# A change to a kernel

A Trainium2 kernel in raw Bass. Each change is traced through the code before it is run; then its result is given, and at the end why.

## The inputs

From the reference program:

~~~python
D_MODEL = 1024
BATCH = 1
SEQ = 1024
DEPTH = 1
HEAD_DIM = 64
GDN_HEADS = 6
GDN_DIM = GDN_HEADS * HEAD_DIM
GDN_CONV = 4
GDN_CHUNK = 64
NSA_HEADS = 6
NSA_KV_HEADS = 2
NSA_GROUP = NSA_HEADS // NSA_KV_HEADS
NSA_DIM = NSA_HEADS * HEAD_DIM
NSA_KV_DIM = NSA_KV_HEADS * HEAD_DIM
CMP_STRIDE = 16
CMP_LEN = 2 * CMP_STRIDE
SEL_BLOCK = 64
SEL_TOPK = 8
WINDOW = 512
Q_BLOCK = 128
CONV_CH = 256
CONV_WIDTH = 31
MIX_DIM = GDN_DIM + NSA_DIM + CONV_CH
D_FF = 2816
FFN_CONV = 3
ROPE_THETA = 10000.0
EPS = 1e-6
NEG = -1e30
FORCE = 1e4
SPLIT_SIZES = (GDN_DIM, GDN_DIM, GDN_DIM, GDN_DIM, GDN_HEADS, GDN_HEADS,
               NSA_DIM, NSA_KV_DIM, NSA_KV_DIM, NSA_KV_DIM, NSA_KV_DIM, NSA_KV_DIM, NSA_KV_DIM,
               3 * NSA_HEADS, 2 * CONV_CH)
IN_DIM = sum(SPLIT_SIZES)
kernel_name = "hybrid_gdn_nsa_conformer_block"
_drawn_inputs = setup_inputs
def setup_inputs(seed: int = 0) -> dict:
    key = jax.random.key(seed)
    ks = jax.random.split(key, 26)
    f32 = jnp.float32
    nrm = lambda k, shape, sc: jax.random.normal(k, shape, f32) * sc
    gain = lambda k, n: 1.0 + 0.05 * jax.random.normal(k, (DEPTH, n), f32)
    dt = jnp.exp(jax.random.uniform(ks[10], (DEPTH, GDN_HEADS), f32, math.log(1e-3), math.log(1e-1)))
    return {
        "x": jax.random.normal(ks[0], (BATCH, SEQ, D_MODEL), f32),
        "positions": (jnp.arange(SEQ, dtype=jnp.int32)[None, :]
                      + jax.random.randint(ks[1], (BATCH, 1), 0, SEQ, dtype=jnp.int32)),
        "norm_mix_pre": gain(ks[2], D_MODEL),
        "norm_mix_post": gain(ks[3], D_MODEL),
        "norm_ffn_pre": gain(ks[4], D_MODEL),
        "norm_ffn_post": gain(ks[5], D_MODEL),
        "w_in": nrm(ks[6], (DEPTH, D_MODEL, IN_DIM), D_MODEL ** -0.5),
        "w_out": nrm(ks[7], (DEPTH, MIX_DIM, D_MODEL), MIX_DIM ** -0.5),
        "gdn_conv_w": nrm(ks[8], (DEPTH, GDN_CONV, 3 * GDN_DIM), GDN_CONV ** -0.5),
        "gdn_a_log": jnp.log(jax.random.uniform(ks[9], (DEPTH, GDN_HEADS), f32, 1.0, 16.0)),
        "gdn_dt_bias": dt + jnp.log(-jnp.expm1(-dt)),
        "gdn_norm_g": gain(ks[11], HEAD_DIM),
        "nsa_cmp_wk": nrm(ks[12], (DEPTH, CMP_LEN, HEAD_DIM, HEAD_DIM), (CMP_LEN * HEAD_DIM) ** -0.5),
        "nsa_cmp_wv": nrm(ks[13], (DEPTH, CMP_LEN, HEAD_DIM, HEAD_DIM), (CMP_LEN * HEAD_DIM) ** -0.5),
        "nsa_cmp_pe_k": nrm(ks[14], (DEPTH, CMP_LEN, HEAD_DIM), 0.02),
        "nsa_cmp_pe_v": nrm(ks[15], (DEPTH, CMP_LEN, HEAD_DIM), 0.02),
        "cc_dw_w": nrm(ks[16], (DEPTH, CONV_WIDTH, CONV_CH), CONV_WIDTH ** -0.5),
        "cc_dw_b": nrm(ks[17], (DEPTH, CONV_CH), 0.02),
        "cc_ln_g": gain(ks[18], CONV_CH),
        "cc_ln_b": nrm(ks[19], (DEPTH, CONV_CH), 0.02),
        "ffn_w_up": nrm(ks[20], (DEPTH, D_MODEL, 2 * D_FF), D_MODEL ** -0.5),
        "ffn_conv_w": nrm(ks[21], (DEPTH, FFN_CONV, 2 * D_FF), FFN_CONV ** -0.5),
        "ffn_w_down": nrm(ks[22], (DEPTH, D_FF, D_MODEL), D_FF ** -0.5),
    }
def setup_inputs(seed=0):
    import zlib
    import numpy as np
    out = dict(_drawn_inputs(seed))
    spreads = {}
    factors = {'nsa_cmp_pe_k': 22.322, 'nsa_cmp_pe_v': 4.584, 'cc_dw_b': 3.027, 'cc_ln_b': 5.28}
    for name, (base, spread) in spreads.items():
        noise = np.random.default_rng([zlib.crc32(name.encode()), seed]).standard_normal(out[name].shape)
        drawn = base * np.exp(spread * noise) if base else spread * noise
        out[name] = __import__('jax').numpy.asarray(drawn.astype(out[name].dtype))
    for name, factor in factors.items():
        out[name] = (out[name] * factor).astype(out[name].dtype)
    return out
~~~

## The kernel

This version passes the check below. Parts that the changes do not touch are left out, as marked.

~~~python
import math
from contextlib import ExitStack
import numpy as np
import concourse.bass as bass
from concourse import mybir
F32 = mybir.dt.float32
BF16 = mybir.dt.bfloat16
I32 = mybir.dt.int32
F32R = mybir.dt.float32r
ACT = mybir.ActivationFunctionType
ALU = mybir.AluOpType
AX = mybir.AxisListType
P = 128
S = 1024
D = 1024
NT = S // P
KD = D // P
HD = 64
GH = 6
GDIM = GH * HD
CH = 64
NH = 6
KV = 2
# ... lines 24 to 33 left out
DFF = 2816
NF = DFF // P
# ... lines 36 to 62 left out
    def view(self, at, shape, dtype=F32):
        words = int(np.prod(shape)) // (2 if dtype == BF16 else 1)
        v = self.arena[:, at:at + words]
        if dtype != F32:
            v = v.bitcast(dtype)
        if len(shape) > 1:
            names = " ".join(f"d{i}" for i in range(len(shape)))
            v = v.rearrange(f"p ({names}) -> p {names}", **{f"d{i}": n for i, n in enumerate(shape)})
        return v
# ... lines 72 to 78 left out
        self.sem, self.n = sem, 0
# ... lines 80 to 85 left out
SPLIT_W = 1.0 / 64
def inv_freq():
    return (1.0 / (np.float32(THETA) ** (np.arange(0, HD, 2, dtype=np.float32) / np.float32(HD)))).astype(np.float32)
PC_GMIX, PC_GFFN, PC_GCONV, PC_CCW, PC_CCB, PC_LNG, PC_LNB, PC_GNG = 0, 8, 16, 52, 114, 116, 118, 120
# ... lines 90 to 112 left out
    for t, kind, kv in GROUPS:
# ... lines 114 to 125 left out
    at, places, after = 0, [], []
# ... lines 127 to 161 left out
    "vccocwcccwcmpppmwwopp"
)
_next = {name: iter(steps) for name, steps in THREADS.items()}
# ... lines 165 to 170 stand in the diff
    "qkv_st": ("prow_in", 224),
    "qk_in0": ("pos_in", 64),
# ... lines 173 to 188 left out
    "up_hi": ("w_hi", 36),
    "up_tap": ("tm_act", 16),
    "up_silu": ("cu_out", 4),
# ... lines 192 to 198 stand in the diff
    "v_hn": ("v_hn", 0),
    "wo_lv": ("conv_done", 9),
    "wo_used": ("b_dm", 16),
    "up_c1": ("rot_mul", 16),
    "up_conv": ("up_conv", 0),
    "f_y": ("cc_ag", 8),
    "wo_lo": ("w_lo", 28),
    "x1": ("h_lo", 8),
# ... lines 207 to 213 stand in the diff
    "xr_in0": ("x_in0", 32),
    "xr_in1": ("x_in1", 32),
    "xr_in2": ("gmix_in", 16),
    "up_st0": ("x_in2", 32),
# ... lines 218 to 222 left out
    "dn_st3": ("w_st3", 64),
    "x1r0": ("x_in0", 80),
# ... lines 225 to 232 stand in the diff
        def sem(name):
            if name not in sem_names:
                sem_names[name] = ctx.enter_context(nc.semaphore(name))
            return sem_names[name]
        def late(name, value=0):
            early, base = LATE[name]
            return sem(early), base + value
        arena_at = -(-nc.sbuf_base // 32) * 32
        arena = ctx.enter_context(nc.sbuf_tensor("arena", [P, 53200], F32))
        R = Regions(arena)
# ... lines 243 to 245 left out
        def rounded(name, at, shape):
            return shaped(nc.alloc_sbuf_tensor_at(name, [P, math.prod(shape)], F32R, offset=arena_at + 4 * at), shape)
        def plain(name, at, shape):
            return shaped(nc.alloc_sbuf_tensor_at(name, [P, math.prod(shape)], F32, offset=arena_at + 4 * at), shape)
        psum = ctx.enter_context(nc.psum_tensor("psum", [P, 8, 512], F32))
# ... lines 251 to 444 left out
        wo_q = [rounded(f"wo_q{c}", w + 1024, [D]) for c, w in enumerate(wo_at)]
        wo_st = [R.view(w, [D]) for w in (48224, 49248)]
        x1 = [R.view(20480 + 1024 * c, [D]) for c in range(2)]
        xr = [R.view(w, [D]) for w in (22528, 23552, 28672)]
# ... lines 449 to 456 stand in the diff
        up_at = (*slot_at[:3], 8192, 12288)
        up_slot = lambda u: 3 + u if u < 2 else u % 3
        up_st = [R.view(w, [KD, P]) for w in up_at]
# ... lines 460 to 481 stand in the diff
        conf_ps = psum[:, 4:8, :].rearrange("p a b -> p (a b)")
        block = ctx.enter_context(nc.Block())
# ... lines 484 to 539 left out
        for t, kind, _ in GROUPS:
# ... lines 541 to 558 left out
            sp.wait_ge(sem("w_lo"), 26)
            compress_load(sp, "nsa_cmp_wk", wck, "wck_in")
            sp.wait_ge(*late("qkv_st", 16 * 9))
            sp.wait_ge(sem("w_lo"), len(PIECES))
# ... lines 563 to 716 left out
        def mixer_act(act):
            flat = lambda x: x.rearrange("p h d -> p (h d)")
            def I0():
# ... lines 720 to 722 left out
                for c in range(2):
                    for par, rows in enumerate((LO, HI)):
                        src = psum[rows, 2, 128 + 64 * c:176 + 64 * c].rearrange("p (t h e) -> p t h e", t=NT, e=2)[:, :, :, par]
# ... lines 726 to 746 left out
                act.wait_ge(sem("g_ss"), t + 1)
                act.activation(rs, ss, ACT.Ln, bias=eps_c).then_inc(sem("g_ln"), 1)
                act.wait_ge(sem("g_ln"), t + 1)
                act.activation(rs, rs, ACT.Exp, scale=-0.5).then_inc(sem("g_rs"), 1)
# ... lines 751 to 770 left out
                    act.wait_ge(sem("c_ss"), t)
# ... lines 772 to 776 left out
                act.wait_ge(sem("c_ss"), t + 1)
# ... lines 778 to 838 left out
        def mixer_dve(v):
# ... lines 840 to 859 left out
                v.tensor_reduce(ss, sq, AX.X, ALU.add).then_inc(sem("g_ss"), 1)
            def A1n(t):
                v.wait_ge(sem("g_rs"), t + 1)
# ... lines 863 to 912 left out
                v.tensor_reduce(ss2, sq2, AX.X, ALU.add).then_inc(sem("c_ss"), 1)
# ... lines 914 to 929 left out
            def Nc1(t):
                v.wait_ge(sem("n_cm"), t + 1)
                ps = heads(psum[:, 4, 0:GDIM])
# ... lines 933 to 998 left out
        def mixer_pe(pe):
# ... lines 1000 to 1065 left out
            def per_chunk(out, lhs, rhs, start=True):
                for h in range(GH):
                    for rows in (LO, HI):
                        ins = pe.matmul(out[rows, h * CH:(h + 1) * CH], lhs[rows, h], rhs[rows, h], start=start, stop=True,
                                        skip_group_check=True)
# ... lines 1071 to 1132 left out
            def B3(t, c):
# ... lines 1134 to 1136 left out
                for h in range(GH):
                    ins = pe.matmul(psum[O_AT[c], 2, h * CH:(h + 1) * CH], QTc[t % 2][rows, h], vn[rows, h], start=False, stop=True,
                                    skip_group_check=True)
# ... lines 1140 to 1152 left out
                pe.wait_ge(sem("q_lo"), t + 1)
# ... lines 1154 to 1320 left out
        def wout_act(act):
# ... lines 1322 to 1336 left out
            def H(t):
                act.wait_ge(*late("v_tp", t + 1))
# ... lines 1339 to 1343 left out
        def wout_dve(v):
            def W1(t):
# ... lines 1346 to 1348 left out
                if t >= 2:
                    v.wait_ge(sem(f"x1_st{t % 2}"), 16 * (t // 2))
# ... lines 1351 to 1360 left out
            def H(t):
                v.wait_ge(*late("v_hi", t + 1))
                v.scalar_tensor_tensor(out=h2_of(h2_q, t), in0=h2_of(h2_p, t), scalar=1.0 - 1.0 / SPLIT_W,
                                       in1=tq_ps(t), op0=ALU.mult, op1=ALU.add).then_inc(late("v_lo")[0], 1)
            wrun(dict(P=W1, N=WN, H=H, S=lambda t: mix_split_lo(v, t)))
        def up_products(pe, u, halves, ks=range(KD)):
            j, g = divmod(u, 2)
# ... lines 1368 to 1374 stand in the diff
            def turn(t):
                pe.wait_ge(*late("v_hn", t + 1))
                if t and t < NT - 1:
                    pe.wait_ge(*late("v_lo", t))
                for k in range(KD):
                    ins = pe.transpose(tq_ps(t)[:, k // HT, k % HT], hn2[t % 3][:, k * P:(k + 1) * P], ident)
                ins.then_inc(late("v_tp")[0], 1)
            def up_begin(u, ks=range(KD)):
                if ks[0] == 0:
                    if u == 0:
                        pe.wait_ge(*late("v_lo", HT))
                    pe.wait_ge(*late("up_lo", u + 1))
# ... lines 1387 to 1410 left out
            up_begin(2, range(HT, KD))
        NU = 2 * NF
        def up_load(sp, u):
# ... lines 1414 to 1423 stand in the diff
                act.wait_ge(*late("up_mm", u - 2))
            act.activation(up_p[up_slot(u)], up_st[up_slot(u)], ACT.Copy, scale=1.0 - SPLIT_W).then_inc(late("up_hi")[0], 1)
        def up_split_lo(pool, u):
            pool.wait_ge(*late("up_hi", u + 1))
            pool.tensor_tensor(up_q[up_slot(u)], up_st[up_slot(u)], up_p[up_slot(u)], ALU.subtract).then_inc(late("up_lo")[0], 1)
        def tap(n, u):
# ... lines 1430 to 1490 stand in the diff
            if k == NF - 1:
                act.wait_ge(*late("dn_t", HT * m + HT))
            else:
                act.wait_ge(*late("dn_mm", (NF - 1) * m + k + 1))
        def dn_split_hi(act, kk):
# ... lines 1496 to 1518 stand in the diff
            v.scalar_tensor_tensor(out=ap_q[kk % 4], in0=ap_p[kk % 4], scalar=1.0 - 1.0 / SPLIT_W, in1=act_rows(kk),
                                   op0=ALU.mult, op1=ALU.add).then_inc(late("ap_lo")[0], 1)
        def down_load(sp, kk):
# ... lines 1522 to 1533 stand in the diff
            def stores(m):
                for t in range(HT * m, HT * m + HT):
                    for c in range(2 if t == NT - 1 else 1):
# ... lines 1537 to 1546 stand in the diff
                if kk == NF + 11:
                    stores(0)
                if kk == NF + 15:
                    sp.wait_ge(sem("stored"), 16 * HT)
# ... lines 1551 to 1553 left out
        def down_act(act):
            act.preload_act_table_set("natural_log_exp_and_others")
            def norm(t):
                act.wait_ge(*late("dn_t", t + 1))
                act.activation(junk2, dn_ps[t % HT], ACT.Square, accum_out=wss[:, t:t + 1]).then_inc(late("f_sq")[0], 1)
                act.wait_ge(*late("f_sq", t + 1))
                act.activation(wrs[:, t:t + 1], wss[:, t:t + 1], ACT.Ln, bias=eps_w, scale=1.0 / D).then_inc(late("f_ln")[0], 1)
                act.wait_ge(*late("f_ln", t + 1))
                act.activation(wrs[:, t:t + 1], wrs[:, t:t + 1], ACT.Exp, scale=-0.5).then_inc(late("f_rs")[0], 1)
# ... lines 1563 to 1570 left out
        def down_dve(v):
            def finish(t):
# ... lines 1573 to 1575 left out
                if t >= HT:
                    v.wait_ge(sem("fin_v"), t - HT + 1)
# ... lines 1578 to 1605 left out
        def down_pe(pe):
# ... lines 1607 to 1619 left out
            for m in range(2):
                k0 = NF * m
                tiles = range(HT * m, HT * m + HT)
                for part in (tiles[:HT - 1], tiles[HT - 1:]):
                    for k in range(2):
                        ready(k0 + k)
# ... lines 1626 to 1633 stand in the diff
                own_k = 4 if m else 2
                for k in range(2, NF - own_k):
                    ready(k0 + k)
# ... lines 1637 to 1646 left out
        def piece_load(sp, n):
            kind, c = PIECES[n]
            st, _ = piece(n)
            if 3 <= n < 22:
                sp.wait_ge(sem("w_lo"), n - 2)
            elif n == 23:
                sp.wait_ge(sem("w_lo"), 23)
            elif n == 24:
                sp.wait_ge(sem("w_lo"), 24)
# ... lines 1656 to 1659 left out
            elif n == 27:
                sp.wait_ge(sem("w_lo"), 25)
# ... lines 1662 to 1665 left out
                    sp.wait_ge(sem("w_hi"), n)
# ... lines 1667 to 1687 left out
                    act.wait_ge(sem("w_lo"), 22)
# ... lines 1689 to 1696 left out
            act.activation(p, st, ACT.Copy, scale=1.0 - SPLIT_W).then_inc(sem("w_hi"), 1)
        def split_lo(pool, n):
            st, (p, q) = piece(n)
            pool.wait_ge(sem("w_hi"), n + 1)
            pool.tensor_tensor(q, st, p, ALU.subtract).then_inc(sem("w_lo"), 1)
# ... lines 1702 to 1710 left out
        def silu(act, c):
            act.wait_ge(sem("conv_done"), c + 1)
            act.activation(y_qkv[c % 3], y_qkv[c % 3], ACT.Silu).then_inc(sem("qkv_ready"), 1)
            if c:
                qkv_store(act, c - 1)
# ... lines 1716 to 1718 left out
        def k_hi(act, t):
# ... lines 1720 to 1723 left out
                .then_inc(sem("k_hi"), 1)
        def k_lo(v, t):
            v.wait_ge(sem("k_hi"), t + 1)
            v.scalar_tensor_tensor(out=ks[t % 2][:, :, 1], in0=ks[t % 2][:, :, 0], scalar=1.0 - 1.0 / SPLIT_W,
                                   in1=kr[t % 2].rearrange("p w (k d) -> p (w k) d", k=KV), op0=ALU.mult, op1=ALU.add)\
                .then_inc(sem("k_lo"), 1)
        def q_hi(act, t):
            act.wait_ge(sem("rot"), 2 * NT + 2 * t + 2)
            act.activation(qs[t][:, :, 0], qtmp[t % 2], ACT.Copy, scale=1.0 - SPLIT_W).then_inc(sem("q_hi"), 1)
        def q_lo(pool, t):
            pool.wait_ge(sem("q_hi"), t + 1)
            pool.tensor_tensor(qs[t][:, :, 1], qtmp[t % 2], qs[t][:, :, 0], ALU.subtract).then_inc(sem("q_lo"), 1)
# ... lines 1736 to 1751 left out
            pe.wait_ge(sem("k_lo"), t + 1)
# ... lines 1753 to 1819 left out
                    pool.wait_ge(sem("w_lo"), AFTER_CM[i][-1] + 1)
# ... lines 1821 to 1825 left out
                    pool.wait_ge(sem("k_lo"), t - 1)
# ... lines 1827 to 1839 left out
                    pool.wait_ge(sem("q_lo"), t - 1)
# ... lines 1841 to 1855 left out
        def _(act):
# ... lines 1857 to 1876 left out
            for i in range(U_KC):
                ps = cm_ps[i % 2]
# ... lines 1879 to 1884 left out
                elif i < U_Z:
# ... lines 1886 to 1889 left out
                    act.activation(y_qkv[c % 3], ps, ACT.Copy,
                                   scale=pcol[:, PC_GCONV + 27 + c:PC_GCONV + 28 + c]).then_inc(sem("tap0"), 1)
# ... lines 1892 to 1899 left out
            for t in range(NT):
                act.wait_ge(sem("tm_done"), t + 1)
                act.activation(val[:, t], tm_bank("KV", t).rearrange("p (w c) -> p w c", w=4)[:, 1:4:2, :], ACT.Copy,
                               scale=1.0 / SPLIT_W).then_inc(sem("tm_act"), 1)
# ... lines 1904 to 1909 left out
            for t in range(NT):
                act.wait_ge(sem("tm_done"), NT + t + 1)
                ps = tm_bank("Q", t)
# ... lines 1913 to 1942 left out
        def _(v):
# ... lines 1944 to 2004 left out
            for i in range(U_KC):
# ... lines 2006 to 2009 left out
                elif U_CONV <= i < U_Z:
                    c = i - U_CONV
                    y, ps = y_qkv[c % 3], cm_ps[i % 2]
# ... lines 2013 to 2021 left out
                            ins.then_inc(sem("conv_done"), 1)
# ... lines 2023 to 2029 left out
            for n in range(2 * NT):
                b, t = divmod(n, NT)
                s = t % 2
                ps = tm_bank(("KV", "Q")[b], t)
# ... lines 2034 to 2037 left out
                    v.wait_ge(sem("k_lo"), NT)
# ... lines 2039 to 2087 left out
        def _(pe):
# ... lines 2089 to 2091 left out
                pe.wait_ge(sem("w_lo"), PIECES.index((kind, c)) + 1)
# ... lines 2093 to 2095 left out
                    pe.wait_ge(sem("conv_done") if i - 2 < U_Z else sem("z_out"), i - 1 - (U_CONV if i - 2 < U_Z else U_Z))
# ... lines 2097 to 2128 left out
            for n, (name, t) in enumerate(TM_STEPS):
# ... lines 2130 to 2136 left out
                for k in range(KD):
                    if t == 0 and k % 2 == 0:
                        pe.wait_ge(sem("w_lo"), 1 + max(PIECES.index((name.lower(), c)) for c in range(k // 2 + 1)))
# ... lines 2140 to 2154 left out
def kernel(**inputs):
# ... lines 2156 to 2159 left out
    for name in INPUTS:
        v = np.ascontiguousarray(inputs[name])
        arrays["in_" + name] = v
        a[name] = nc.dram_tensor("in_" + name, v.shape, mybir.dt.from_np(v.dtype), kind="ExternalInput").ap()
    inv = inv_freq().reshape(1, HD // 2)
    arrays["inv_freq"] = inv
    a["inv"] = nc.dram_tensor("inv_freq", inv.shape, F32, kind="ExternalInput").ap()
# ... lines 2167 to 2172 stand in the diff
~~~

## The check

Each version is built for the chip and then run in the instruction-level simulator with its race detector on. The run must end, and the outputs must be finite and agree with the reference within bounds. A version can fail by a data race, a semaphore race, a deadlock, NaN or inf, wrong values, a read of memory that it has not written, or a refusal by the build. The simulator fills memory that was never written with NaN and refuses most reads of bytes that still belong to an earlier tile. The race detector takes semaphore waits and drains, with what follows from them, as order. Queue order serves between TensorE's matmuls and transposes, except in the row-tile case below; on another engine it does not order a compute instruction's write after an earlier compute instruction's read, whatever the distance. It also counts as data races, when nothing orders them, two engines on one PSUM bank and 32-partition quadrant, reads included; two matmuls from different row tiles of one tiling mode into one bank and quadrant; and two Pool instructions in which different Q7 cores both read or both write the same 16 partitions, the cores being counted from each operand's start partition. A wait on an engine's compute instruction covers its earlier compute instructions. Most reads of SBUF or PSUM bytes last written under another tensor's name are refused, padding included.

## Change 1, to the kernel above

~~~diff
--- before.py
+++ after.py
@@ -165,6 +165,12 @@
 MIX = [next(_next[name]) for name in ORDER]
 assert not any(list(left) for left in _next.values())
 HT = NT // 2
+CLASSIC = 3
+MULTS = [(1, CLASSIC)]
+for _j in range(CLASSIC, NF):
+    MULTS += [(i, _j) for i in (5, 6, 2, 7)] + [(1, _j + 1)] * (_j + 1 < NF) + [(i, _j) for i in (4, 3)]
+PRODUCTS = len(MULTS)
+RING = 5
 LATE = {
     "n_cv": ("prow_zeroed", 1),
     "n_ou": ("pos_zeroed", 1),
@@ -192,7 +198,7 @@
     "f_sq": ("ssq", 24),
     "f_ln": ("rms", 16),
     "f_rs": ("tap0", 17),
-    "dn_hi": ("w_hi", 80),
+    "dn_hi": ("w_hi", 36 + 2 * CLASSIC + PRODUCTS),
     "ap_hi": ("rope_tab", 2),
     "ap_lo": ("rot", 40),
     "w_y": ("h_scaled", 8),
@@ -207,7 +213,7 @@
     "v_lo": ("rot", 32),
     "up_lo": ("w_lo", 33),
     "up_prod": ("ident_ready", 2),
-    "dn_lo": ("w_lo", 77),
+    "dn_lo": ("w_lo", 33 + 2 * CLASSIC + PRODUCTS),
     "fin": ("h_lo", 16),
     "wo_st0": ("w_st0", 160),
     "wo_st1": ("w_st1", 112),
@@ -225,8 +231,19 @@
     "x1r1": ("x_in1", 80),
     "x1r2": ("gpost_in", 32),
     "x1r3": ("gp_in", 32),
+    "sw_st0": ("x_in2", 64),
+    "sw_st1": ("x_in3", 64),
+    "t_f": ("k_lo", 8),
+    "t_pool": ("q_lo", 8),
+    "t_hi": ("k_hi", 8),
+    "t_lo": ("q_hi", 8),
+    "s_add": ("g_ss", 8),
+    "c_cp": ("g_rs", 8),
+    "c_add": ("c_ss", 8),
+    "act_st0": ("wck_in", 32),
+    "act_st1": ("wcv_in", 32),
 }
-def build(nc, a, out, scratch, qkv_mid):
+def build(nc, a, out, scratch, qkv_mid, act_mid):
     ctx = ExitStack()
     with ctx:
         sem_names = {}
@@ -449,8 +466,8 @@
         hn2 = xr
         gpost_mix = R.view(32768, [D])
         gffn = R.view(33792, [D])
-        h2_p = rounded("h2_p", 34816, [KD, S])
-        h2_q = rounded("h2_q", 43008, [KD, S])
+        h2_p = rounded("h2_p", 34816, [2, KD, S // 2])
+        h2_q = rounded("h2_q", 43008, [2, KD, S // 2])
         wss, wrs = stat_a[:, 0:2 * NT], stat_b[:, 0:2 * NT]
         act_f = [R.view(w, [S]) for w in [*range(0, 15360, S), *range(20480, 28672, S)]][:NF]
         slot_at = (28672, 31744, 15360, 34816)
@@ -460,22 +477,44 @@
         up_p = [rounded(f"up_p{c}", w + 1024, [KD, P]) for c, w in enumerate(up_at)]
         up_q = [rounded(f"up_q{c}", w + 2048, [KD, P]) for c, w in enumerate(up_at)]
         y_up = [R.view(18432 + 1024 * c, [S]) for c in range(2)]
-        dn_slot = (2, 0, 1, 3)
+        dn_slot = (0, 1, 3, 2)
         dn_st = [R.view(slot_at[c], [D]) for c in dn_slot]
         dn_p = [rounded(f"dn_p{c}", slot_at[c] + 1024, [D]) for c in dn_slot]
         dn_q = [rounded(f"dn_q{c}", slot_at[c] + 2048, [D]) for c in dn_slot]
-        ap_at = (52176, 27648, 37888, 38912)
+        ap_at = (52176, 39936, 37888, 38912)
         ap_p = [rounded(f"ap_p{c}", w, [HT * P]) for c, w in enumerate(ap_at)]
         ap_q = [rounded(f"ap_q{c}", w + HT * P, [HT * P]) for c, w in enumerate(ap_at)]
         gpost_ffn = R.view(40960, [D])
         y_dn = R.view(43008, [NT, D])
         x1r = lambda t: y_dn[:, (t + HT) % NT]
-        junk2 = R.view(39936, [D])
+        junk2 = R.view(41984, [D])
         dn_ps = [psum[:, 2 * c:2 * c + 2, :].rearrange("p a b -> p (a b)") for c in range(HT)]
         tq_ps = lambda t: (psum[:, 6:8, :] if t < NT - 1 else psum[:, 1:4:2, :]).rearrange("p a (k c) -> p a k c", c=P)
-        h2_of = lambda h, t: h[:, :, t * P:(t + 1) * P].rearrange("p (a k) c -> p a k c", a=2)
+        h2_of = lambda h, t: h[:, t // HT, :, t % HT * P:(t % HT + 1) * P].rearrange("p (a k) c -> p a k c", a=2)
         wm_ps = [psum[:, 2 * c:2 * c + 2, :].rearrange("p a b -> p (a b)") for c in range(3)]
         up_ps = [psum[:, 4 * c:4 * c + 4, :].rearrange("p (g a) b -> p g (a b)", g=2) for c in range(2)]
+        HALF = S // 2
+        x_quad = lambda h, kh, th: h[:, th, HT * kh:HT * kh + HT]
+        t_at = {5: 3072, 6: 7168, 7: 11264}
+        t_p = {i: rounded(f"t_p{i}", w, [HT, HALF]) for i, w in t_at.items()}
+        t_q = {i: rounded(f"t_q{i}", w + 2048, [HT, HALF]) for i, w in t_at.items()}
+        t_f = {i: R.view(w, [HT, HALF]) for i, w in ((5, 20480), (7, 22528), (6, 24576), (4, 26624))}
+        x_at = {1: (0, 0), 2: (1, 0), 3: (1, 1), 4: (0, 1)}
+        x_p = {**t_p, **{i: x_quad(h2_p, *q) for i, q in x_at.items()}}
+        x_q = {**t_q, **{i: x_quad(h2_q, *q) for i, q in x_at.items()}}
+        sw = [R.view(w, [2, KD, P]) for w in (28672, 20480)]
+        s_e1 = [R.view(w, [HT, P]) for w in (30720, 22528)]
+        s_e2 = [R.view(w, [HT, P]) for w in (31232, 23040)]
+        w_of = lambda j, g, kh: sw[j % 2][:, g, HT * kh:HT * kh + HT]
+        slab_at = (23552, 24576, 25600, 31744, 32768)
+        slab_p = [rounded(f"slab_p{n}", w, [HT, P]) for n, w in enumerate(slab_at)]
+        slab_q = [rounded(f"slab_q{n}", w + 512, [HT, P]) for n, w in enumerate(slab_at)]
+        c_a = [R.view(w, [S]) for w in (15360, 19456)]
+        c_b = [R.view(w, [S]) for w in (33792, 18432)]
+        y_a = [R.view(w, [S]) for w in (16384, 27648)]
+        y_b = [R.view(w, [S]) for w in (17408, 26624)]
+        mult_ps = lambda i, j: psum[:, 4 * (j % 2) + {1: 0, 6: 0, 7: 0, 4: 0, 2: 1, 5: 2, 3: 2}[i], :]
+        left, right = slice(0, HALF), slice(HALF, S)
         cm_ps = [psum[:, 2 * s:2 * s + 2, :].rearrange("p a b -> p (a b)") for s in range(2)]
         x_ps = [psum[:, 4 + 2 * s:6 + 2 * s, :].rearrange("p a b -> p (a b)") for s in range(2)]
         glu = x_ps
@@ -1368,7 +1407,7 @@
             for k in ks:
                 for w, x in ((up_p[up_slot(u)], h2_p), (up_q[up_slot(u)], h2_q)):
                     for h in halves:
-                        ins = pe.matmul(up_ps[j % 2][:, g, h * 512:(h + 1) * 512], w[:, k], x[:, k, h * 512:(h + 1) * 512],
+                        ins = pe.matmul(up_ps[j % 2][:, g, h * 512:(h + 1) * 512], w[:, k], x[:, h, k],
                                         start=k == 0 and x is h2_p, stop=True, skip_group_check=True)
             return ins
         def wout_pe(pe):
@@ -1414,10 +1453,62 @@
             j, g = divmod(u, 2)
             sp.dma_start(up_st[up_slot(u)], a["ffn_w_up"][0].rearrange("(k p) n -> p k n", p=P)[:, :, j * P + g * DFF:(j + 1) * P + g * DFF])\
                 .then_inc(late(f"up_st{u % 3}")[0], 16)
+        def mult_at(i, j):
+            return MULTS.index((i, j))
+        def mult_done(eng, i, j):
+            eng.wait_ge(*late("up_mm", 2 * CLASSIC + mult_at(i, j) + 1))
+        def part_done(eng, i, j):
+            eng.wait_ge(*late("up_lo", 2 * CLASSIC + mult_at(i, j) + 1))
+        CONV_B, CONV_A = 1, 2
+        def conv_done(eng, j, which):
+            eng.wait_ge(*late("up_conv", 2 * j + which))
+        S_ADDS = (5, 6, 7, 3)
+        def sum_done(eng, i, j):
+            eng.wait_ge(*late("s_add", len(S_ADDS) * (j - CLASSIC) + S_ADDS.index(i) + 1))
+        C_COPIES = [(1, CLASSIC)]
+        for j_ in range(CLASSIC, NF):
+            C_COPIES += [(6, j_), (7, j_)] + [(1, j_ + 1)] * (j_ + 1 < NF) + [(4, j_)]
+        def copy_done(eng, i, j):
+            eng.wait_ge(*late("c_cp", C_COPIES.index((i, j)) + 1))
+        C_ADDS = [x for j_ in range(CLASSIC, NF) for x in ([(3, j_ - 1)] * (j_ > CLASSIC) + [(2, j_), (5, j_)])] + [(3, NF - 1)]
+        def add_done(eng, i, j):
+            eng.wait_ge(*late("c_add", C_ADDS.index((i, j)) + 1))
+        def sum_source(i, j):
+            return {1: w_of(j, 0, 0), 2: w_of(j, 0, 1), 3: s_e1[j % 2], 4: w_of(j, 1, 1), 5: s_e1[j % 2], 6: s_e2[j % 2], 7: w_of(j, 1, 0)}[i]
+        def pair_landed(eng, j):
+            eng.wait_ge(*late(f"sw_st{j % 2}", 32 * ((j - CLASSIC) // 2 + 1)))
+        def pair_load(sp, j):
+            for g in range(2):
+                sp.dma_start(sw[j % 2][:, g], a["ffn_w_up"][0].rearrange("(k p) n -> p k n", p=P)[:, :, j * P + g * DFF:(j + 1) * P + g * DFF])\
+                    .then_inc(late(f"sw_st{j % 2}")[0], 16)
+        def spill(sp, j):
+            sp.wait_ge(*late("up_prod", j + 1))
+            sp.dma_start(act_mid[j], y_b[j % 2]).then_inc(late(f"act_st{j % 2}")[0], 16)
+        def spilled(eng, j):
+            eng.wait_ge(*late(f"act_st{j % 2}", 16 * len([x for x in range(CLASSIC, j + 1) if x % 2 == j % 2])))
         def up_loads(sp):
-            for u in range(3, NU):
+            for u in range(3, 2 * CLASSIC):
                 sp.wait_ge(*late("up_lo", u - 2))
                 up_load(sp, u)
+            sp.wait_ge(*late("t_lo", 2))
+            pair_load(sp, CLASSIC)
+            sp.wait_ge(*late("up_mm", 4))
+            pair_load(sp, CLASSIC + 1)
+            for j in range(CLASSIC, NF):
+                if j + 2 < NF:
+                    part_done(sp, 4, j)
+                    sum_done(sp, 3, j)
+                    pair_load(sp, j + 2)
+                elif j == NF - 2:
+                    part_done(sp, 3, j)
+                    down_load(sp, 0)
+                else:
+                    mult_done(sp, 1, j)
+                    down_load(sp, 2)
+                    mult_done(sp, 6, j)
+                    down_load(sp, 1)
+                if j > CLASSIC:
+                    spill(sp, j - 1)
         def up_split_hi(act, u):
             act.wait_ge(*late(f"up_st{u % 3}", 16 * (u // 3 + 1)))
             if u >= 3:
@@ -1430,61 +1521,294 @@
             j, g = divmod(u, 2)
             col = PC_FCONV + (2 * n + g) * NF + j
             return pcol[:, col:col + 1]
-        def up_y(u):
-            j, g = divmod(u, 2)
-            return act_f[j] if g else y_up[j % 2]
+        def split_mult_hi(act, i, j):
+            n = mult_at(i, j)
+            if n >= RING:
+                act.wait_ge(*late("up_mm", 2 * CLASSIC + n - RING + 1))
+            elif n == 0:
+                act.wait_ge(*late("t_lo", 2))
+            elif n < 3:
+                act.wait_ge(*late("t_lo", 3))
+            else:
+                act.wait_ge(*late("up_mm", 2 * CLASSIC - 1))
+            if i in S_ADDS:
+                sum_done(act, i, j)
+            else:
+                pair_landed(act, j)
+            act.activation(slab_p[n % RING], sum_source(i, j), ACT.Copy, scale=1.0 - SPLIT_W).then_inc(late("up_hi")[0], 1)
+        def split_mult_lo(pool, i, j):
+            n = mult_at(i, j)
+            pool.wait_ge(*late("up_hi", 2 * CLASSIC + n + 1))
+            pool.tensor_tensor(slab_q[n % RING], sum_source(i, j), slab_p[n % RING], ALU.subtract).then_inc(late("up_lo")[0], 1)
         def up_act(act):
             for s in range(2):
                 act.wait_ge(sem(f"x1_st{s}"), 16 * NT // 2)
-            for u in range(NU):
+            def classic_tap(u):
                 j, g = divmod(u, 2)
                 act.wait_ge(*late("up_mm", u + 1))
                 if g == 0 and j >= 2:
                     act.wait_ge(*late("up_prod", j - 1))
-                act.activation(up_y(u), up_ps[j % 2][:, g], ACT.Copy, scale=tap(2, u)).then_inc(late("up_tap")[0], 1)
-                if u + 3 < NU:
-                    up_split_hi(act, u + 3)
+                act.activation(act_f[j] if g else y_up[j % 2], up_ps[j % 2][:, g], ACT.Copy, scale=tap(2, u)).then_inc(late("up_tap")[0], 1)
+            def t_hi(i, n, made, count):
+                act.wait_ge(*late(made, count))
+                if i == 6:
+                    act.wait_ge(*late("up_mm", 1))
+                if i == 7:
+                    act.wait_ge(*late("up_mm", 2))
+                if i == 4:
+                    act.wait_ge(*late("up_mm", 2 * CLASSIC))
+                act.activation(x_p[i], t_f[i], ACT.Copy, scale=SPLIT_W).then_inc(late("t_hi")[0], 1)
+            def silu(j):
+                if j < CLASSIC:
+                    act.wait_ge(*late("up_conv", 2 * j + 1))
+                    y = y_up[j % 2]
                 else:
-                    dn_split_hi(act, u + 3 - NU)
-                if u == NU - 3:
+                    conv_done(act, j, CONV_A)
+                    y = y_a[j % 2]
+                act.activation(y, y, ACT.Silu).then_inc(late("up_silu")[0], 1)
+            def copied(i, j):
+                mult_done(act, i, j)
+                dst = {1: c_a[j % 2][:, left], 6: c_a[j % 2][:, right], 7: c_b[j % 2][:, right], 4: c_b[j % 2][:, left]}[i]
+                if i == 1 and j >= CLASSIC + 2:
+                    conv_done(act, j - 2, CONV_A)
+                if i == 1 and j == CLASSIC:
+                    act.wait_ge(*late("up_prod", 2))
+                if i == 7 and j >= CLASSIC + 2:
+                    conv_done(act, j - 2, CONV_B)
+                if i == 7 and j == CLASSIC:
+                    act.wait_ge(*late("up_prod", 3))
+                act.activation(dst, mult_ps(i, j), ACT.Copy).then_inc(late("c_cp")[0], 1)
+            def tap_b(j):
+                add_done(act, 5, j)
+                copy_done(act, 4, j)
+                if j >= CLASSIC + 2:
+                    spilled(act, j - 2)
+                act.activation(y_b[j % 2], c_b[j % 2], ACT.Copy, scale=tap(2, 2 * j + 1)).then_inc(late("up_tap")[0], 1)
+            def tap_a(j):
+                add_done(act, 3, j)
+                add_done(act, 2, j)
+                if j >= CLASSIC + 2:
+                    act.wait_ge(*late("up_prod", j - 1))
+                act.activation(y_a[j % 2], c_a[j % 2], ACT.Copy, scale=tap(2, 2 * j)).then_inc(late("up_tap")[0], 1)
+            t_hi(5, 0, "t_f", 3)
+            classic_tap(0)
+            up_split_hi(act, 3)
+            t_hi(7, 1, "t_pool", 1)
+            classic_tap(1)
+            up_split_hi(act, 4)
+            silu(0)
+            classic_tap(2)
+            up_split_hi(act, 5)
+            t_hi(6, 2, "t_f", 6)
+            classic_tap(3)
+            silu(1)
+            split_mult_hi(act, *MULTS[0])
+            classic_tap(4)
+            split_mult_hi(act, *MULTS[1])
+            split_mult_hi(act, *MULTS[2])
+            split_mult_hi(act, *MULTS[3])
+            classic_tap(5)
+            split_mult_hi(act, *MULTS[4])
+            copied(1, CLASSIC)
+            t_hi(4, 3, "t_pool", 2)
+            for j in range(CLASSIC, NF):
+                more = j + 1 < NF
+                if j > CLASSIC:
+                    tap_b(j - 1)
+                if more:
+                    split_mult_hi(act, 1, j + 1)
+                if j > CLASSIC:
+                    tap_a(j - 1)
+                else:
+                    silu(CLASSIC - 1)
+                split_mult_hi(act, 4, j)
+                copied(6, j)
+                split_mult_hi(act, 3, j)
+                if more:
+                    split_mult_hi(act, 5, j + 1)
+                else:
+                    dn_split_hi(act, 0)
                     act_split_hi(act, 0)
+                copied(7, j)
+                if j > CLASSIC:
+                    silu(j - 1)
+                if more:
+                    split_mult_hi(act, 6, j + 1)
+                    copied(1, j + 1)
+                    split_mult_hi(act, 2, j + 1)
+                copied(4, j)
+                if more:
+                    split_mult_hi(act, 7, j + 1)
+                else:
+                    dn_split_hi(act, 1)
                     act_split_hi(act, 1)
-                if u == NU - 1:
-                    act_split_hi(act, 2)
-                if g:
-                    act.wait_ge(*late("up_conv", u))
-                    act.activation(y_up[j % 2], y_up[j % 2], ACT.Silu).then_inc(late("up_silu")[0], 1)
+            tap_b(NF - 1)
+            dn_split_hi(act, 2)
+            act_split_hi(act, 2)
+            tap_a(NF - 1)
+            silu(NF - 1)
         def up_pool(pool):
-            for u in range(NU):
+            def prod(j):
+                pool.wait_ge(*late("up_silu", j + 1))
+                pool.wait_ge(*late("up_conv", 2 * j + 2))
+                x, y = (y_up[j % 2], act_f[j]) if j < CLASSIC else (y_a[j % 2], y_b[j % 2])
+                pool.tensor_tensor(y, x, y, ALU.mult).then_inc(late("up_prod")[0], 1)
+            up_split_lo(pool, 3)
+            up_split_lo(pool, 4)
+            pool.wait_ge(*late("t_f", 4))
+            pool.tensor_tensor(t_f[7], t_f[6], t_f[7], ALU.subtract).then_inc(late("t_pool")[0], 1)
+            prod(0)
+            up_split_lo(pool, 5)
+            pool.wait_ge(*late("t_f", 6))
+            pool.tensor_tensor(t_f[4], t_f[4], t_f[6], ALU.subtract).then_inc(late("t_pool")[0], 1)
+            prod(1)
+            for n in range(RING):
+                split_mult_lo(pool, *MULTS[n])
+            for j in range(CLASSIC, NF):
+                more = j + 1 < NF
+                if more:
+                    split_mult_lo(pool, 1, j + 1)
+                if j == CLASSIC:
+                    prod(CLASSIC - 1)
+                split_mult_lo(pool, 4, j)
+                split_mult_lo(pool, 3, j)
+                if more:
+                    split_mult_lo(pool, 5, j + 1)
+                else:
+                    dn_split_lo(pool, 0)
+                if j > CLASSIC:
+                    prod(j - 1)
+                if more:
+                    for i in (6, 2, 7):
+                        split_mult_lo(pool, i, j + 1)
+            dn_split_lo(pool, 1)
+            dn_split_lo(pool, 2)
+            prod(NF - 1)
+        def up_dve(v):
+            def classic_conv(u):
                 j, g = divmod(u, 2)
-                if u + 3 < NU:
-                    up_split_lo(pool, u + 3)
+                ps, y = up_ps[j % 2][:, g], act_f[j] if g else y_up[j % 2]
+                conv(ps, y, u, u + 1)
+            def conv(c, y, u, count):
+                v.wait_ge(*late("up_tap", count))
+                v.scalar_tensor_tensor(out=y[:, 1:S], in0=c[:, 0:S - 1], scalar=tap(1, u), in1=y[:, 1:S],
+                                       op0=ALU.mult, op1=ALU.add).then_inc(late("up_c1")[0], 1)
+                v.wait_ge(*late("up_c1", count))
+                v.scalar_tensor_tensor(out=y[:, 2:S], in0=c[:, 0:S - 2], scalar=tap(0, u), in1=y[:, 2:S],
+                                       op0=ALU.mult, op1=ALU.add).then_inc(late("up_conv")[0], 1)
+            def conv_b(j):
+                conv(c_b[j % 2], y_b[j % 2], 2 * j + 1, 2 * j + CONV_B)
+            def conv_a(j):
+                conv(c_a[j % 2], y_a[j % 2], 2 * j, 2 * j + CONV_A)
+            def whole(i):
+                v.scalar_tensor_tensor(out=t_f[i], in0=x_quad(h2_p, *T_FROM[i]), scalar=1.0 / SPLIT_W - 1.0, in1=x_quad(h2_q, *T_FROM[i]),
+                                       op0=ALU.mult, op1=ALU.add).then_inc(late("t_f")[0], 1)
+            T_FROM = {5: (0, 0), 7: (0, 1), 6: (1, 1), 4: (1, 0)}
+            def t_lo(i, n):
+                v.wait_ge(*late("t_hi", n + 1))
+                v.scalar_tensor_tensor(out=x_q[i], in0=x_p[i], scalar=1.0 - 1.0 / SPLIT_W, in1=t_f[i], op0=ALU.mult, op1=ALU.add)\
+                    .then_inc(late("t_lo")[0], 1)
+            def weight_sum(i, j):
+                if i == 5:
+                    pair_landed(v, j)
+                    if j >= CLASSIC + 2:
+                        part_done(v, 3, j - 2)
+                    out, x, y, op = s_e1[j % 2], w_of(j, 1, 0), w_of(j, 1, 1), ALU.add
+                elif i == 6:
+                    sum_done(v, 5, j)
+                    out, x, y, op = s_e2[j % 2], s_e1[j % 2], w_of(j, 0, 0), ALU.subtract
+                elif i == 7:
+                    sum_done(v, 5, j)
+                    out, x, y, op = w_of(j, 1, 0), w_of(j, 0, 0), w_of(j, 1, 0), ALU.subtract
                 else:
-                    dn_split_lo(pool, u + 3 - NU)
-                if g:
-                    pool.wait_ge(*late("up_silu", j + 1))
-                    pool.wait_ge(*late("up_conv", u + 1))
-                    pool.tensor_tensor(act_f[j], y_up[j % 2], act_f[j], ALU.mult).then_inc(late("up_prod")[0], 1)
-        def up_dve(v):
-            for u in range(NU):
-                j, g = divmod(u, 2)
-                ps, y = up_ps[j % 2][:, g], up_y(u)
-                v.wait_ge(*late("up_tap", u + 1))
-                v.scalar_tensor_tensor(out=y[:, 1:S], in0=ps[:, 0:S - 1], scalar=tap(1, u), in1=y[:, 1:S],
-                                       op0=ALU.mult, op1=ALU.add).then_inc(late("up_c1")[0], 1)
-                v.wait_ge(*late("up_c1", u + 1))
-                v.scalar_tensor_tensor(out=y[:, 2:S], in0=ps[:, 0:S - 2], scalar=tap(0, u), in1=y[:, 2:S],
-                                       op0=ALU.mult, op1=ALU.add).then_inc(late("up_conv")[0], 1)
-                if u == NU - 2:
+                    sum_done(v, 6, j)
+                    part_done(v, 5, j)
+                    out, x, y, op = s_e1[j % 2], w_of(j, 0, 1), s_e2[j % 2], ALU.subtract
+                v.tensor_tensor(out, x, y, op).then_inc(late("s_add")[0], 1)
+            def added(i, j):
+                mult_done(v, i, j)
+                src, dst = {2: (1, c_a[j % 2][:, left]), 5: (7, c_b[j % 2][:, right]), 3: (6, c_a[j % 2][:, right])}[i]
+                copy_done(v, src, j)
+                v.tensor_tensor(dst, dst, mult_ps(i, j), ALU.add).then_inc(late("c_add")[0], 1)
+            v.wait_ge(*late("wo_mm", NT))
+            v.wait_ge(*late("v_tp", NT))
+            for s in range(2):
+                v.wait_ge(sem(f"x1_st{s}"), 16 * NT // 2)
+            v.wait_ge(*late("v_lo", NT))
+            whole(5)
+            whole(7)
+            v.wait_ge(*late("t_f", 2))
+            v.tensor_tensor(t_f[5], t_f[7], t_f[5], ALU.subtract).then_inc(late("t_f")[0], 1)
+            classic_conv(0)
+            whole(6)
+            t_lo(5, 0)
+            classic_conv(1)
+            whole(4)
+            v.wait_ge(*late("t_pool", 1))
+            v.tensor_tensor(t_f[6], t_f[6], t_f[5], ALU.subtract).then_inc(late("t_f")[0], 1)
+            t_lo(7, 1)
+            classic_conv(2)
+            t_lo(6, 2)
+            classic_conv(3)
+            for i in (5, 6, 7):
+                weight_sum(i, CLASSIC)
+            classic_conv(4)
+            weight_sum(3, CLASSIC)
+            classic_conv(5)
+            t_lo(4, 3)
+            for j in range(CLASSIC, NF):
+                more = j + 1 < NF
+                if j > CLASSIC:
+                    added(3, j - 1)
+                if more:
+                    weight_sum(5, j + 1)
+                if j > CLASSIC:
+                    conv_b(j - 1)
+                    conv_a(j - 1)
+                added(2, j)
+                if more:
+                    weight_sum(6, j + 1)
+                else:
                     act_split_lo(v, 0)
-                    act_split_lo(v, 1)
+                added(5, j)
+                if more:
+                    weight_sum(7, j + 1)
+                    weight_sum(3, j + 1)
+            act_split_lo(v, 1)
+            added(3, NF - 1)
+            conv_b(NF - 1)
+            conv_a(NF - 1)
         def up_pe(pe):
             pe.wait_ge(*late("v_lo", NT))
-            for u in range(NU):
+            for u in range(2 * CLASSIC):
                 pe.wait_ge(*late("up_lo", u + 1))
                 if u >= 4:
                     pe.wait_ge(*late("up_conv", u - 3))
                 up_products(pe, u, (1,) if u < 3 else (0, 1)).then_inc(late("up_mm")[0], 1)
+            for n, (i, j) in enumerate(MULTS):
+                pe.wait_ge(*late("up_lo", 2 * CLASSIC + n + 1))
+                if i == 1 and j < CLASSIC + 2:
+                    pe.wait_ge(*late("up_conv", 2 * j - 2))
+                elif i == 1:
+                    copy_done(pe, 4, j - 2)
+                elif i == 2 and j >= CLASSIC + 2:
+                    add_done(pe, 2, j - 2)
+                elif i == 5:
+                    if j >= CLASSIC + 2:
+                        add_done(pe, 3, j - 2)
+                    pe.wait_ge(*late("t_lo", 3))
+                elif i in (6, 7):
+                    copy_done(pe, {6: 1, 7: 6}[i], j)
+                elif i == 4:
+                    copy_done(pe, 7, j)
+                    pe.wait_ge(*late("t_lo", 4))
+                elif i == 3:
+                    add_done(pe, 5, j)
+                for k in range(HT):
+                    for w, x in ((slab_p[n % RING], x_p[i]), (slab_q[n % RING], x_q[i])):
+                        ins = pe.matmul(mult_ps(i, j), w[:, k], x[:, k], start=k == 0 and x is x_p[i] and i not in (6, 7, 3, 4),
+                                        stop=True, skip_group_check=True)
+                ins.then_inc(late("up_mm")[0], 1)
         DN = 2 * NF
         def dn_used(act, kk):
             m, k = divmod(kk, NF)
@@ -1496,23 +1820,43 @@
             act.wait_ge(*late(f"dn_st{kk % 4}", 16 * (kk // 4 + 1)))
             if kk >= 4:
                 dn_used(act, kk - 4)
-            else:
-                act.wait_ge(*late("up_mm", min(NU - 2 + kk, NU)))
+            elif kk == 1:
+                mult_done(act, 2, NF - 1)
             act.activation(dn_p[kk % 4], dn_st[kk % 4], ACT.Copy, scale=1.0 - SPLIT_W).then_inc(late("dn_hi")[0], 1)
         def dn_split_lo(eng, kk):
             eng.wait_ge(*late("dn_hi", kk + 1))
+            if kk == 1:
+                conv_done(eng, NF - 2, CONV_B)
+            elif kk == 2:
+                mult_done(eng, 2, NF - 1)
+            elif kk == 3:
+                spilled(eng, NF - 2)
             eng.tensor_tensor(dn_q[kk % 4], dn_st[kk % 4], dn_p[kk % 4], ALU.subtract).then_inc(late("dn_lo")[0] if kk < 3 else sem("dn_lv"), 1)
         def dn_ready(eng, kk):
             eng.wait_ge(*late("dn_lo", kk + 1)) if kk < 3 else eng.wait_ge(sem("dn_lv"), kk - 2)
         def act_rows(kk):
             m, k = divmod(kk, NF)
             return act_f[k][:, HT * P * m:HT * P * (m + 1)]
+        RELOADS = [NF * m + k for m in range(2) for k in range(CLASSIC, NF - 1)]
+        def act_landed(eng, kk):
+            n = RELOADS.index(kk)
+            eng.wait_ge(sem(f"act_ld{n % 4}"), 16 * (n // 4 + 1))
+        def act_reload(sp, kk):
+            m, k = divmod(kk, NF)
+            n = RELOADS.index(kk)
+            if n >= 4:
+                act_landed(sp, RELOADS[n - 4])
+            sp.dma_start(act_rows(kk), act_mid[k][:, HT * P * m:HT * P * (m + 1)]).then_inc(sem(f"act_ld{n % 4}"), 16)
         def act_split_hi(act, kk):
             act.wait_ge(*late("up_prod", min(kk, NF - 1) + 1))
+            if CLASSIC <= kk % NF < NF - 1:
+                act_landed(act, kk)
             if kk >= 4:
                 dn_used(act, kk - 4)
-            elif kk >= 2:
-                act.wait_ge(*late("up_mm", NU))
+            elif kk == 2:
+                mult_done(act, 2, NF - 1)
+            elif kk:
+                mult_done(act, 4, NF - 1)
             act.activation(ap_p[kk % 4], act_rows(kk), ACT.Copy, scale=SPLIT_W).then_inc(late("ap_hi")[0], 1)
         def act_split_lo(v, kk):
             v.wait_ge(*late("ap_hi", kk + 1))
@@ -1522,12 +1866,13 @@
             k = kk % NF
             sp.dma_start(dn_st[kk % 4], a["ffn_w_down"][0, k * P:(k + 1) * P, :]).then_inc(late(f"dn_st{kk % 4}")[0], 16)
         def down_loads(sp):
-            for kk in range(3):
-                sp.wait_ge(*late("up_lo", NU - 2 + kk))
-                down_load(sp, kk)
-            for s in range(2):
-                sp.wait_ge(sem(f"x1_st{s}"), 16 * NT // 2)
-            sp.wait_ge(*late("up_mm", NU))
+            conv_done(sp, NF - 2, CONV_A)
+            down_load(sp, 3)
+            for j in range(CLASSIC, NF - 1):
+                spilled(sp, j)
+            sp.wait_ge(*late("up_mm", 2 * CLASSIC + PRODUCTS))
+            for kk in RELOADS[:3]:
+                act_reload(sp, kk)
             def x1_loads(m):
                 for t in range(HT):
                     sp.dma_start(x1r(HT * m + t), scratch[(HT * m + t) * P:(HT * m + t + 1) * P, :]).then_inc(late(f"x1r{t}")[0], 16)
@@ -1537,10 +1882,11 @@
                         sp.wait_ge(sem("fin_v"), t + 1 + c)
                         cols = slice(c * D // 2, (c + 1) * D // 2) if t == NT - 1 else slice(0, D)
                         sp.dma_start(out[0, t * P:(t + 1) * P, cols], y_dn[:, t, cols]).then_inc(sem("stored"), 16)
-            for kk in range(3, DN):
-                if kk >= 4:
-                    dn_ready(sp, kk - 4)
+            for kk in range(4, DN):
+                dn_ready(sp, kk - 4)
                 down_load(sp, kk)
+                if kk + 2 in RELOADS:
+                    act_reload(sp, kk + 2)
                 if kk == 8:
                     sp.dma_start(gpost_ffn, a["norm_ffn_post"][0].partition_broadcast(P)).then_inc(sem("gpost2_in"), 16)
                     x1_loads(0)
@@ -1626,8 +1972,13 @@
                         for t in part:
                             if k == 0 and m:
                                 pe.wait_ge(*late("f_y", t - HT + 1))
-                            elif k == 0:
-                                pe.wait_ge(*late("up_conv", NU - HT + 1 + t))
+                            elif k == 0 and t == 1:
+                                add_done(pe, 3, NF - 2)
+                            elif k == 0 and t == 2:
+                                copy_done(pe, 4, NF - 1)
+                                add_done(pe, 2, NF - 1)
+                            elif k == 0 and t == HT - 1:
+                                add_done(pe, 3, NF - 1)
                             ins = pair(k0 + k, t, k == 0, False)
                         if part[-1] == tiles[-1]:
                             ins.then_inc(late("dn_mm")[0], 1)
@@ -2167,6 +2518,7 @@
     out = nc.dram_tensor("out_0", (1, S, D), F32, kind="ExternalOutput").ap()
     scratch = nc.dram_tensor("x_mid", (S, D), F32, kind="Internal").ap()
     qkv_mid = nc.dram_tensor("qkv_mid", (9, P, S), F32, kind="Internal").ap()
-    build(nc, a, out, scratch, qkv_mid)
+    act_mid = nc.dram_tensor("act_mid", (NF, P, S), F32, kind="Internal").ap()
+    build(nc, a, out, scratch, qkv_mid, act_mid)
     r = run_bass_kernel_spmd(nc, [arrays], core_ids=[0])
     return r.results[0]["out_0"]
~~~

### Trace

1. Diff, in order.
 - `MULTS`: products for blocks j = 3..21, with a five-slab ring.
 - `LATE`: new bases for `dn_hi` and `dn_lo`; aliases on x_in2, x_in3, k_lo, q_lo, k_hi, q_hi, g_ss, g_rs, c_ss, wck_in and wcv_in.
 - `build` takes DRAM `act_mid`.
 - Views: `h2_p`/`h2_q` become [2, KD, 512]; `dn_slot`, `ap_at` and `junk2` move; `t_*`, `sw`, `s_e*`, `slab_*`, `c_*`, `y_*` and `mult_ps` are added.
 - `up_products` indexes `x[:, h, k]`.
 - Loads, splits, ACT, Pool, DVE and PE loops of the up stage are rewritten.
 - Down stage: new waits, `act_reload`, and first-use PSUM waits.

2. Is the algebra right? A11, A12, A21, A22 are `w_of` gates by K halves. The sums are 5 = A21+A22, 6 = S1-A11, 7 = A11-A21, 3 = A12-S2. On the other side T1 = B12-B11, T3 = B22-B12, T2 = B22-T1, and `t_f[4]` is B21-T2. Bank 0 of the group accumulates P1, P6, P7, P4; bank 2 accumulates P5, P3. Then `c_a` left = P1+P2, `c_a` right = P1+P6+P5+P3, `c_b` right = P1+P6+P7+P5, and `c_b` left = P1+P6+P7+A22(B21-T2). These are the four Winograd outputs, signs included. `whole` gives 63p+q, which restores h.

3. Do counts agree? `PRODUCTS` = 1 + 19*6 + 18 = 133. Classic units give 6, so `up_hi` ends at 36+139 and `up_lo` at 33+139, the new down bases. ACT issues (1,3),(5,3),(6,3),(2,3),(7,3), then (1,4),(4,3),(3,3),(5,4),(6,4),(2,4),(7,4), matching `MULTS`. Pool follows the same list. x_in2 starts at 32 and receives u = 0 and 3, reaching 64, the `sw_st0` base. The base 32 for wck_in depends on omitted `compress_load` lines and is left open.

4. PSUM reuse. For j=3, bank 4 belonged to classic j=1; PE waits `up_conv` 4, covering units 2 and 3. For j=4, it waits 6, covering units 4 and 5. In a middle trip j=10, product 1 waits copy 4 of j=8, product 2 waits add 2 of j=8, and product 5 waits add 3 of j=8. Products 6, 7, 4 and 3 each wait for the previous reader of their bank. The Trainium skill's PSUM page says a matmul without `first_mm` adds where the bit is set; products 6, 7, 4, 3 follow one with `start` in the same bank. This closes.

5. `c_a[1]` at 19456 is `y_up[1]`: `copied(1, 3)` waits `up_prod` 2. `c_b[1]` at 18432 is `y_up[0]`: `copied(7, 3)` waits `up_prod` 3. `c_a[0]` at 15360 is slot 2 of u=5: product (1,4) comes after all classic matmuls. For j=5 `tap_b` waits `spilled` of 3 and `tap_a` waits `up_prod` 4, so the Pool read of `y_a[1]` is done.

6. Regions under the temporaries: `t_f[5]` 20480..22528, `t_f[7]` 22528..24576, `t_f[6]` 24576..26624, `t_f[4]` 26624..28672. `sw[1]` at 20480 is loaded after `t_lo` 2. The DVE reads of `t_f[5]`, including the subtraction into `t_f[6]`, precede that second `t_lo`, so the load is ordered. `s_e1[1]` at 22528 is written after `pair_landed`, which inherits the same wait. Slab 0 at 23552 is written after `t_lo` 2, which waits `t_hi` 2, which waits `t_pool` 1; the Pool write of `t_f[7]` is covered.

7. Slabs 1 and 2 occupy 24576..25600 and 25600..26624, exactly `t_f[6]`. Who reads `t_f[6]` last? There are three readers after `t_f` 6: ACT's `t_hi(6, 2, "t_f", 6)`, DVE's `t_lo(6, 2)`, and Pool's
 `pool.tensor_tensor(t_f[4], t_f[4], t_f[6], ALU.subtract).then_inc(late("t_pool")[0], 1)`,
 whose completion is `t_pool` 2.

8. ACT's write of `slab_p[1]` (24576..25088) is `split_mult_hi(act, *MULTS[1])`, n=1, product (5,3). Its waits are `t_lo` 3 and `sum_done` of (5,3). `t_lo` 3 needs `t_hi` 3, which needs `t_f` 6; that is where the Pool read is released, not where it ends. `sum_done` is a DVE event after `pair_landed(3)`; SP waited `up_lo` 3 and `t_lo` 2 there. Neither path includes `t_pool` 2.

9. Could an earlier ACT wait cover it? Pool's order is split 3, split 4, the `t_f[7]` subtraction, `prod(0)`, split 5, the `t_f[4]` subtraction, `prod(1)`. `classic_tap(4)` waits `up_prod` j-1 = 1, meaning `prod(0)`, ahead of the read. It also waits `up_mm` 5, needing `up_lo` 5, Pool's split 4, again ahead. `silu(1)` waits DVE. `copied(1, CLASSIC)` waits `up_prod` 2, which would cover the read, but stands after `MULTS[1]` to `MULTS[4]`. `t_hi(4, 3, "t_pool", 2)` is later still. Even `classic_tap(5)` needs only `up_lo` 6, before the subtraction.

10. Other engines give no path: DVE waits `t_pool` 1 only before `t_lo(7, 1)`, and its classic convolutions wait ACT taps. Thus Pool's read of `t_f[6]` and ACT's writes of `slab_p[1]` and `slab_p[2]` have no order. Pool's own `slab_q[1]` write after that read has only `up_hi` 8 in front, equally unconnected to the read's completion; under the stated check, Pool queue order does not serve there.

11. Remaining places, briefly. `slab_p[3]` at 31744 waits `up_mm` 5, the end of u=4. `x_p[4]` overwrites quadrant (0,1) after `up_mm` 6. The move of `junk2` to 41984 and of the second `ap` buffer to 39936 stays inside former `h2_p`; `ap` 1 waits product (4,21), the last reader of quadrant (0,1).

12. Weighing: algebra, counts and PSUM order hold where visible. The missing `t_pool` 2 dependency before slab 1 leaves a same-bytes read and write unordered on every build, since the detector goes by waits. It occurs early in the up stage, ahead of anything doubtful in the down stage. The forecast is a data race on 24576..26624.

Verdict before the run: it fails with a data race (chance of passing: 10 in 100).

### Result

The version deadlocked.

~~~text
DeadlockException: Deadlock detected!
simulate(): machine quiescent with 19 timeline(s) still parked — deadlock:
  core 0 I-1243: parked on SemWait { wait: SyncWait { sync_type: semaphore, id: 115, ant_name: Some("w_hi"), wait_mode: sem_ge_imm, wait_value: Some(41), wait_reg: None }, receive_overhead_ns: 35 }
  core 0 I-13157: parked on SemWait { wait: SyncWait { sync_type: semaphore, id: 113, ant_name: Some("w_lo"), wait_mode: sem_ge_imm, wait_value: Some(38), wait_reg: None }, receive_overhead_ns: 12 }
  core 0 I-3128: parked on SemWait { wait: SyncWait { sync_type: semaphore, id: 156, ant_name: Some("q_lo"), wait_mode: sem_ge_imm, wait_value: Some(9), wait_reg: None }, receive_overhead_ns: 4 }
  core 0 I-368: parked on SemWait { wait: SyncWait { sync_type: semaphore, id: 139, ant_name: Some("q_hi"), wait_mode: sem_ge_imm, wait_value: Some(10), wait_reg: None }, receive_overhead_ns: 0 }
  core 0 I-6007: parked on SemWait { wait: SyncWait { sync_type: semaphore, id: 189, ant_name: Some("tm_act"), wait_mode: sem_ge_imm, wait_value: Some(18), wait_reg: None }, receive_overhead_ns: 7 }
[cut]
~~~

## Trying a fix

The visible part of the cut message closes a ring. ACT is parked on `q_lo` 9, `t_pool` 1, in `t_hi(7, 1, "t_pool", 1)`. Pool is parked on `w_hi` 41, `up_hi` 5, in `up_split_lo(pool, 4)`, which the change puts before the `t_f[7]` subtraction that raises `t_pool`. ACT raises `up_hi` 5 only after `t_hi(7)`. PE (`w_lo` 38, `up_lo` 5), SP (`q_hi` 10, `t_lo` 2) and DVE (`tm_act` 18, `up_tap` 2) are victims. The subtraction must precede split 4; its `t_f` 4 needs only `up_tap` 1. Moving it in Pool keeps ACT's order. Behind this stands the race of steps 7 to 10: slabs 1 and 2 need `t_pool` 2 before ACT writes them, so the `n < 3` branch gets that wait.

~~~diff
--- before.py
+++ after.py
@@ -1530,4 +1530,5 @@
             elif n < 3:
                 act.wait_ge(*late("t_lo", 3))
+                act.wait_ge(*late("t_pool", 2))
             else:
                 act.wait_ge(*late("up_mm", 2 * CLASSIC - 1))
@@ -1655,7 +1656,7 @@
                 pool.tensor_tensor(y, x, y, ALU.mult).then_inc(late("up_prod")[0], 1)
             up_split_lo(pool, 3)
-            up_split_lo(pool, 4)
             pool.wait_ge(*late("t_f", 4))
             pool.tensor_tensor(t_f[7], t_f[6], t_f[7], ALU.subtract).then_inc(late("t_pool")[0], 1)
+            up_split_lo(pool, 4)
             prod(0)
             up_split_lo(pool, 5)
~~~

After the swap Pool reaches `t_pool` 1 with only `up_hi` 4 and `t_f` 4 behind it, both raised before ACT parks. The new `t_pool` 2 wait needs `up_hi` 6, `up_silu` 1 and `t_f` 6, all produced before `MULTS[1]`, so it forms no ring. No count changes. The walk through the later trips finds each wait served; the risk left is in the down stage, in `compress_load` counts and in earlier users of the reused regions, whose lines are left out. Chance of passing: 72 in 100.

The patched version failed with a semaphore race.

~~~text
SemaphoreRace: SP (I-368) increments semaphore 104:x_in3 from 64 to 80 and is not ordered after Activation (I-3133)'s wait for it >= 64, which can be met by SP (I-364) (incremented it to 64) and also by this update: on hardware the wait may pass after either.
~~~

### A second try, on top of the first

The first try's deadlock is gone; a semaphore race that it hid now shows. `sw_st1` starts at `x_in3` 64, and the first DMA of `pair_load(sp, CLASSIC)` raises it from 64 to 80. The wait for 64 is very likely ACT's `up_st1` wait in `up_split_hi(act, 4)`; the `up_st1` entry is left out. SP waits only `t_lo` 2 before that load. `t_lo` 2 follows `t_hi(7)`, which ACT issues ahead of `classic_tap(1)` and split 4, so the increment follows neither the wait nor the landing of u = 4. The change replaced the u = 7 load, which had waited `up_lo` 5. A wait for `up_hi` 5 restores the order. `pair_load(sp, CLASSIC + 1)` on `x_in2` already has it through `up_mm` 4; later pairs follow `part_done` and `sum_done`.

~~~diff
--- before.py
+++ after.py
@@ -1491,4 +1491,5 @@
                 sp.wait_ge(*late("up_lo", u - 2))
                 up_load(sp, u)
+            sp.wait_ge(*late("up_hi", 5))
             sp.wait_ge(*late("t_lo", 2))
             pair_load(sp, CLASSIC)
~~~

`up_hi` 5 is raised by ACT's split of u = 4, whose own wait comes before it, so the increment to 80 is ordered after that wait. Split 4 needs the u = 4 load, issued earlier by SP, and `up_mm` 2; ACT's first `pair_landed` stands after it, so no ring forms. No count changes. The spill semaphores are ordered trip by trip through `spilled`. Left-out bases, earlier users of reused regions and the down stage remain the risk. Chance of passing: 70 in 100.

The patched version passed the check.

The pass confirms the order with `up_hi` 5; the patched version was not run on a chip. It cures the fault, and puts the j = 3 pair load behind ScalarE's split of u = 4. SP waiting `up_lo` 5 would also do. No run tested the `t_pool` 2 hunk alone. "needs only `up_tap` 1" is false: `wo_mm`, `v_tp`, `x1_st` and `v_lo` waits precede it too. "both raised before ACT parks" is false of `t_f` 4: VectorE raises it, possibly while ACT is already parked, and it needs nothing that ACT issues after that wait. "SP waits only `t_lo` 2" leaves out `up_lo` 3, which gives no order after split 4 either. The first try put the remaining risk in the down stage and in left-out lines, but the second run failed at the first pair load of the up stage, which is printed. That the wait for 64 is the one for u = 4 rests on the left-out `up_st1` entry.

## Why change 1 failed

The deciding rule is this: each engine's stream passes a wait only when it is met. The Trainium skill's PSUM page calls the ScalarE and GpSimd queues strict FIFO, so a chip would hang too. Before the change, ScalarE's tap of unit 2j waited for `up_prod` j-1, and the split that Pool needed to get there had been issued earlier.

The second fault has its own rule: an increment that a wait for at least a count did not count is safe if it is ordered after the wait, or after the increments that the wait counted. It held for the old load of u = 7, and the new pair load had neither order.

The trace in hindsight. Step 9 is where the deadlock was missed, though what it says of the waits holds. It wrote down Pool's order, "split 3, split 4, the `t_f[7]` subtraction", but used it only to look for cover of a read. It assumed that Pool gets past split 4. ScalarE's printed order was not set beside it from the start. Step 3 compared the streams only from `MULTS` on, and step 6 took `t_pool` 1 as reached.

Step 3 also checked the count on x_in2 and not on x_in3, and step 6 ordered the pair load by its bytes alone. A matching base does not order a new increment after an older wait.

Step 12 ranked the race as met first, but ScalarE stops before any slab is written. The race itself holds by the printed waits: nothing orders Pool's read of `t_f[6]` before ScalarE writes `slab_p[1]`. The patched version does not have it, since `act.wait_ge(*late("t_pool", 2))` stands before slabs 1 and 2. That the race alone fails the check is not run.

To carry over. Where a change hand-orders engine streams that signal each other, play them together from their first instruction. Check that no producer of an awaited count must first wait, directly or through other engines, for something that the waiter issues only after that wait. Do this before looking for races behind those waits. Where a change adds or moves increments of a semaphore, as when it gets a second user, check also each wait for at least a count: an increment that the wait does not count is safe if it is ordered after the wait, or after the increments which it counts.
